# A change to a kernel

A Trainium2 kernel in raw Bass. Each change is traced through the code before it is run; then its result is given, and at the end why.

## The inputs

From the reference program:

~~~python
D_MODEL = 1024
BATCH = 1
SEQ = 512
DEPTH = 2
CHUNK = 64
N_MEM = 256
SB_HEADS = 8
SB_HEAD_DIM = 64
SB_WIDTH = SB_HEADS * SB_HEAD_DIM
SB_BLOCK = 128
CV_WIDTH = D_MODEL // 2
CV_KERNEL = 31
SC_WIDTH = D_MODEL // 2
SC_KERNEL = 3
N_BRANCH = 3
OFF_SB = 0
OFF_CV = OFF_SB + 3 * SB_WIDTH
OFF_SC = OFF_CV + 2 * CV_WIDTH
OFF_GATE = OFF_SC + 3 * SC_WIDTH
IN_WIDTH = OFF_GATE + N_BRANCH * D_MODEL
XA_HEADS = 4
XA_HEAD_DIM = D_MODEL // XA_HEADS
PEER_HEADS = 8
N_KEYS = 128
N_EXPERTS = N_KEYS * N_KEYS
PEER_KEY_DIM = 128
PEER_TOPK = 16
PEER_BLOCK = 128
kernel_name = "hybrid_sb_conformer_shortconv_peer_block"
_drawn_inputs = setup_inputs
def setup_inputs(seed: int = 0) -> dict:
    key = jax.random.key(seed)
    ks = jax.random.split(key, 24)
    f32 = jnp.float32
    nrm = lambda k, shape, s: jax.random.normal(k, shape, f32) * s
    gain = lambda k, shape: 1.0 + 0.01 * jax.random.normal(k, shape, f32)
    L, D = DEPTH, D_MODEL
    return {
        "x": jax.random.normal(ks[0], (BATCH, SEQ, D), f32),
        "mem": jax.random.normal(ks[1], (BATCH, N_MEM, D), f32),
        "norm_mix_g": gain(ks[2], (L, D)),
        "w_in": nrm(ks[3], (L, D, IN_WIDTH), D ** -0.5),
        "conv_dw_w": nrm(ks[4], (L, CV_KERNEL, CV_WIDTH), CV_KERNEL ** -0.5),
        "conv_dw_b": nrm(ks[5], (L, CV_WIDTH), 0.01),
        "conv_ln_g": gain(ks[6], (L, CV_WIDTH)),
        "conv_ln_b": nrm(ks[7], (L, CV_WIDTH), 0.01),
        "sc_w": nrm(ks[8], (L, SC_KERNEL, SC_WIDTH), SC_KERNEL ** -0.5),
        "w_branch": nrm(ks[9], (L, N_BRANCH, SB_WIDTH, D), SB_WIDTH ** -0.5),
        "b_gate": nrm(ks[10], (L, N_BRANCH * D), 0.01),
        "w_out": nrm(ks[11], (L, D, D), D ** -0.5),
        "norm_xa_g": gain(ks[12], (L, D)),
        "norm_mem_g": gain(ks[13], (L, D)),
        "xa_wq": nrm(ks[14], (L, D, D), D ** -0.5),
        "xa_wkv": nrm(ks[15], (L, D, 2 * D), D ** -0.5),
        "xa_wo": nrm(ks[16], (L, D, D), D ** -0.5),
        "norm_ffn_g": gain(ks[17], (L, D)),
        "peer_wq": nrm(ks[18], (L, D, PEER_HEADS * 2 * PEER_KEY_DIM), D ** -0.5),
        "peer_keys": nrm(ks[19], (L, PEER_HEADS, 2, N_KEYS, PEER_KEY_DIM), PEER_KEY_DIM ** -0.5),
        "peer_u": nrm(ks[20], (L, N_EXPERTS, D), D ** -0.5),
        "peer_v": nrm(ks[21], (L, N_EXPERTS, D), PEER_HEADS ** -0.5),
        "final_g": gain(ks[22], (D,)),
    }
def setup_inputs(seed=0):
    import zlib
    import numpy as np
    out = dict(_drawn_inputs(seed))
    spreads = {}
    factors = {'conv_ln_g': 3.082,
     'conv_ln_b': 3.306,
     'b_gate': 3.616,
     'norm_xa_g': 5.547,
     'norm_mem_g': 4.755,
     'final_g': 31.926,
     'norm_ffn_g': 3.615}
    for name, (base, spread) in spreads.items():
        noise = np.random.default_rng([zlib.crc32(name.encode()), seed]).standard_normal(out[name].shape)
        drawn = base * np.exp(spread * noise) if base else spread * noise
        out[name] = __import__('jax').numpy.asarray(drawn.astype(out[name].dtype))
    for name, factor in factors.items():
        out[name] = (out[name] * factor).astype(out[name].dtype)
    return out
~~~

## The kernel

This version passes the check below. Parts that the changes do not touch are left out, as marked.

~~~python
from contextlib import ExitStack
import concourse.bass as bass
from concourse import mybir
P = 128
T = 512
D = 1024
KC = D // P
LAYERS = 2
TB = T // P
N_MEM = 256
MB = N_MEM // P
SB_TILES = 4
# ... lines 13 to 17 left out
PH = 8
LISTS = 2 * PH
NK = 128
TOPK = 16
SEL = PH * TOPK
# ... lines 23 to 27 left out
    PAR[_n] = PAR_COLS
    PAR_COLS += _c
GT = P
DT = T - GT
DB = DT // P
FRONT = 12 + 8 + 12
BACK = 8 + 16 + 8 + 8 + 16
GATES = 3 * KC
PAIRS = NK // 2
# ... lines 37 to 48 stand in the diff
SELS = (SEL - SEL_EARLY) // (PAIRS // STEPS)
assert SEL_EARLY % GB == 0 and SELS % GB == 0
USES = FIRST + 4 * PAIRS // 4
G1 = FRONT // 4 + KC
ROUNDED = [KC - 1 + 7 + USES - FIRST] * 3 + [7 + USES - FIRST]
STREAM = 4 * PAIRS
HROWS = 16
ROUNDS = 2 * KC
F32 = mybir.dt.float32
# ... lines 58 to 63 left out
ZW = [T - P * sb for sb in range(TB)]
ZO = [0, 512, 1024, 896]
ZCOLS = sum(ZW)
CONSTS = ("ident", "ones", "negones", "tri", "iota", "negmask", "iota16")
def build_trunk(nc, xT, memT, par_d, const_d, front_d, gates_d, branch_d, back_d, keys_d, expert_d, up_rows, down_rows, outT):
    gate_d = nc.dram_tensor("gate_table", (DB * GROUPS, P, NK, 16), F32, kind="Internal").ap()
    early_d = nc.dram_tensor("early_gelu", (2 * EARLY, P, DT), F32, kind="Internal").ap()
    ctx = ExitStack()
    with ctx:
# ... lines 73 to 97 left out
        E = region(24 * T * 4)
# ... lines 99 to 114 left out
        vtok = place("vtok", F + 24576, [TB, T], F32)
# ... lines 116 to 123 left out
        S = E + 65536 + 4096
# ... lines 125 to 133 left out
        gidx = place("gidx", E + 65536, [SEL], U32)
        gsel = place("gsel", E + 65536 + 512, [SEL], F32)
# ... lines 136 to 139 left out
        picks2 = (place("picks0", S, [SEL], F32), place("picks1", S + 3584, [SEL], F32))
        pick_i = place("pick_i", S + 512, [SEL], U32)
        rank = place("rank", S + 1024, [2, SEL], U32)
        eidx = place("eidx", S + 2048, [3, SEL], F32)
# ... lines 144 to 175 left out
        base_col = small[:, 60:61]
# ... lines 177 to 209 left out
        pick_diff, pick_exp, pick_ready, selT_done, selT_ready = (
            sem(n) for n in ("pick_diff", "pick_exp", "pick_ready", "selT_done", "selT_ready"))
# ... lines 212 to 217 left out
        gt_loaded = [sem(f"gt_loaded{k}") for k in range(2)]
        act_loaded = [sem(f"act_loaded{k}") for k in range(2)]
        xt_turned, xtok_hi, gidx_ready = sem("xt_turned"), sem("xtok_hi"), sem("gidx_ready")
# ... lines 221 to 229 left out
        def _(sp_):
# ... lines 231 to 238 left out
            with eng.Fori(0, LAYERS) as L:
# ... lines 240 to 250 left out
                XB = (BACK - LISTS) // 4
# ... lines 252 to 254 left out
                for s in range(4):
                    feed(s, L, G1 + XB, L * BACK + (s + BACK - LISTS), back_d)
# ... lines 257 to 259 left out
                with eng.Fori(1, LISTS // 4) as i:
                    for s in range(4):
                        feed(s, L, i + (G1 + XB), L * BACK + i * 4 + (s + BACK - LISTS), back_d)
                def stream(n):
                    feed(n % 4, L, FIRST + n // 4, L * STREAM + n, expert_d)
                def store_early(i):
                    for m in range(2):
                        eng.wait_ge(early_ready[m], L * EARLY + (i + 1))
                        eng.dma_start(early_d[2 * i + m], early(i, m)).then_inc(early_stored[2 * (i % 2) + m], 16)
                def store_gates(y):
                    eng.wait_ge(g_copied, L * (DB * P // 4) + (4 * y + 4))
                    eng.dma_start(gate_d[y], gbuf[:, y % 2, :, :]).then_inc(g_stored[y % 2], 16)
                for n in range(4):
                    stream(n)
                for i in range(EARLY):
                    for m in range(2):
                        stream(2 * i + 4 + m)
# ... lines 277 to 283 stand in the diff
                    eng.wait_ge(early_stored[s], (L + 1) * (EARLY // 2 * 16))
                eng.nop(nofuse=True)
                with eng.Fori(0, PAIRS // 2 - 1) as k:
                    for s in range(4):
                        feed(s, L, k + (FIRST + PAIRS // 2 + 1), L * STREAM + k * 4 + (2 * PAIRS + 4 + s), expert_d)
            eng.wait_ge(out_ready, KC)
            eng.dma_start(outT, h[:, :, :]).then_inc(out_stored, 16)
            eng.wait_ge(out_stored, 16)
        @block.gpsimd
        def _(pool):
# ... lines 294 to 302 left out
            def low(s, L, count):
                a, b = SLOT[s], SLOT[s] + 1024
                pool.wait_ge(rounded[s], L * ROUNDED[s] + count)
                eng.tensor_tensor(wlo[:, a:b], raw[:, a:b], whi[:, a:b].bitcast(F32), ALU.subtract).then_inc(split[s], 1)
            def lows(L, n, done):
                with pool.Fori(0, n) as i:
                    for s in range(4):
                        low(s, L, i + ((KC - 1 if s < 3 else 0) + done + 1))
            with pool.Fori(0, LAYERS) as L:
# ... lines 312 to 317 left out
                with pool.Fori(1, KC) as i:
                    for s in range(3):
                        low(s, L, i)
# ... lines 321 to 329 left out
                def up_row(e):
                    if e >= GB:
                        pool.wait_ge(dot_done, L * SEL + (e - GB + 1))
                    pool.nop(nofuse=True)
                    eng.indirect_dma_start(ubuf[:, e % GB, :, :].rearrange("p a b -> p (a b)"), None, up_rows,
                                           bass.IndirectOffsetOnAxis(ap=gidx[:, e:e + 1], axis=0)).then_inc(u_loaded[e % GB], 16)
                def down_row(e):
                    if e >= GB:
                        pool.wait_ge(axpy_done, L * SEL + (e - GB + 1))
                    pool.nop(nofuse=True)
                    eng.indirect_dma_start(vbuf[:, e % GB, :, :].rearrange("p a b -> p (a b)"), None, down_rows,
                                           bass.IndirectOffsetOnAxis(ap=gidx[:, e:e + 1], axis=0)).then_inc(v_loaded[e % GB], 16)
                pool.wait_ge(gidx_ready, L + 1)
                for e in range(GB):
                    up_row(e)
# ... lines 345 to 351 stand in the diff
                            up_row(e + GB)
                    for e in old:
                        if e + GB < SEL:
                            down_row(e + GB)
                    old = new
        @block.scalar
        def _(act):
            A = nc.scalar.activation
# ... lines 360 to 362 left out
            def round_panel(s, L, use):
                act.wait_ge(loaded[s], (L * USES + use + 1) * 16)
                A(whi[:, SLOT[s]:SLOT[s] + 1024], raw[:, SLOT[s]:SLOT[s] + 1024], ACT.Copy).then_inc(rounded[s], 1)
            def norm(L, k, src, w, hi, final=None):
                for c in range(KC):
# ... lines 368 to 371 left out
                    A(sq[:, c % 2, 0:w], src(c), ACT.Square).then_inc(sq_ready, 1)
                act.wait_ge(sq_used, L * NORMS + (k + 1) * KC)
                A(std[:, 0:w], ps[:, 7, 0:w], ACT.Sqrt, scale=1.0 / D, bias=eps6).then_inc(std_ready, 1)
                for c in range(KC if hi is not None else 0):
                    act.wait_ge(xf_ready, L * NORMS + k * KC + c + 1)
                    A(hi[:, c, :], xf[:, c % 2, 0:w], ACT.Copy).then_inc(xhi_ready, 1)
            def load_gates(j, q, y0=0, y1=DB * GROUPS):
                at = act.snap(j * (2 * STEPS) + QUAD * q)
                act.dma_start(gtile[q % 2][:, y0:y1, :, :], gate_d[y0:y1, :, bass.ds(at, QUAD), :].rearrange("h p a t -> p h a t")).then_inc(gt_loaded[q % 2], 16)
            def gates_stored(L, n):
                for s in range(2):
                    act.wait_ge(g_stored[s], (L * (DB * GROUPS // 2) + n) * 16)
                act.nop(nofuse=True)
# ... lines 385 to 389 left out
            with act.Fori(0, LAYERS) as L:
                act.wait_ge(par_loaded, (L + 1) * 16)
                norm(L, 0, lambda c: h[:, c, :], T, xhi, L * KC)
                for i in range(12):
                    panel(i % 4, L, i // 4)
                    A((qT, kT, vT)[i // 4][:, i % 4, :], ps[:, i % 4, :], ACT.Copy, scale=0.125 if i < 4 else 1.0).then_inc(qkv_copied, 1)
                for b in range(TB):
                    act.wait_ge(vt_done, L * TB + b + 1)
                    A(vtok[:, b, :], ps[:, 4 + b, :], ACT.Copy).then_inc(vt_copied, 1)
                def cv(ct):
# ... lines 400 to 402 left out
                    A(xf[:, ct % 2, :], ps[:, n % 4, :], ACT.Sigmoid).then_inc(cv_sig, 1)
                def sc_copy(ct):
# ... lines 405 to 407 left out
                    A(sc_c[:, :], ps[:, n % 4, :], ACT.Copy).then_inc(sc_copied, 1)
                def sc_hi(ct):
                    act.wait_ge(sc_y, L * SB_TILES + ct + 1)
                    A(bhi[:, 8 + ct, :], yt[:, ct % 2, :], ACT.Copy).then_inc(shi_ready, 1)
                for hd in range(SB_HEADS):
                    n = L * SB_HEADS + hd + 1
                    act.wait_ge(z_done, n)
                    A(soft[:, :], zps[:, 0:ZCOLS], ACT.Abs)
                    act.drain()
                    A(soft[:, :], soft[:, :], ACT.Exp, scale=-1.0)
                    act.drain()
                    A(soft[:, :], soft[:, :], ACT.Ln, bias=1.0).then_inc(ln_ready, 1)
                    act.wait_ge(c_done, n)
                    A(soft[:, :], zps[:, 0:ZCOLS], ACT.Exp).then_inc(a_ready, 1)
# ... lines 422 to 427 left out
                    if hd % 2:
                        act.wait_ge(y_done, n)
                        A(bhi[:, hd // 2, :], ps[:, 7, :], ACT.Copy).then_inc(yhi_ready, 1)
# ... lines 431 to 433 left out
                for ct in range(SB_TILES):
# ... lines 435 to 437 left out
                    A(sq[:, ct % 2, :], conv[:, ct, :], ACT.Square).then_inc(dsq_ready, 1)
                act.wait_ge(var_done, (L + 1) * SB_TILES)
                A(std[:, :], ps[:, 7, :], ACT.Sqrt, scale=1.0 / (SB_TILES * P), bias=eps5).then_inc(ln_std, 1)
                for ct in range(SB_TILES):
# ... lines 442 to 444 left out
                    A(bhi[:, 4 + ct, :], conv[:, ct, :], ACT.Copy).then_inc(chi_ready, 1)
                for dt in range(KC):
                    act.wait_ge(mlo_ready, L * KC + dt)
                    for b in range(3):
                        panel(b, L, FRONT // 4 + dt)
                        A(sg[:, b, :], ps[:, b if dt else GATE_BANK0[b], :], ACT.Sigmoid, bias=pc("bg", b * KC + dt)).then_inc(gate_sig, 1)
# ... lines 451 to 458 left out
                for i in range(16):
                    panel(i % 4, L, base + i // 4)
                    A((xkT if i < 8 else xvT)[:, i % 8, :], ps[:, i % 8, 0:N_MEM], ACT.Copy).then_inc(kv_copied, 1)
                    if i >= 8:
                        round_panel(i % 4, L, base + i // 4 + 1)
                def xq_copy(i):
                    panel(i % 4, L, base + 4 + i // 4)
                    A(xqT[:, i, :], ps[:, 2 + i % 2, :], ACT.Copy, scale=XA_DH ** -0.5).then_inc(xq_copied, 1)
                    round_panel(i % 4, L, base + 4 + i // 4 + 1)
                def xv_copy():
                    for m in range(MB):
                        act.wait_ge(xvt_done, L * MB + m + 1)
                        A(xv[:, m, :], ps[:, 4 + 2 * m:6 + 2 * m, :].rearrange("p a b -> p (a b)"), ACT.Copy).then_inc(xvt_copied, 1)
                def xs_exps(hd):
                    act.wait_ge(xs_neg, L * XA_HEADS + hd + 1)
                    for tb in range(TB):
                        a = 8 + 4 * (hd % 2) + tb
                        A(prob[:, hd % 2, tb * N_MEM:(tb + 1) * N_MEM],
                          ps[:, tb // 2, (tb % 2) * N_MEM:(tb % 2 + 1) * N_MEM],
                          ACT.Exp, bias=small[:, a:a + 1], accum_out=small[:, a + 8:a + 9]).then_inc(xs_exp, 1)
                def xt_copies(hd):
                    act.wait_ge(xo_done, L * (XA_HEADS * 2) + hd * 2)
                    for m in range(MB):
                        act.wait_ge(xt_done, L * (XA_HEADS * MB) + hd * MB + m + 1)
                        A(probT[:, m, :], ps[:, 4 + m, :], ACT.Copy).then_inc(xt_copied, 1)
                def xo_copies(hd):
                    for c in range(2):
                        act.wait_ge(xo_done, L * (XA_HEADS * 2) + hd * 2 + c + 1)
                        A(ohi[:, 2 * hd + c, :], ps[:, 6 + c, :], ACT.Copy).then_inc(xohi_ready, 1)
# ... lines 488 to 510 left out
                for l in range(LISTS):
                    panel(l % 4, L, base + 8 + l // 4)
                    if l >= 2:
                        act.wait_ge(score_done, L * LISTS + l - 1)
                    A(pqT[:, l % 2, :], ps[:, l % 4, :], ACT.Copy).then_inc(pq_copied, 1)
                    round_panel(l % 4, L, base + 8 + l // 4 + 1)
                act.wait_ge(xt_turned, L * 2 + 1)
                A(xtok, ps[:, 0:2, :].rearrange("p a (b n) -> p (a b) n", n=GT), ACT.Copy).then_inc(xtok_hi, 1)
                def early_pair(i, sels=()):
                    for m in range(2):
                        if m:
                            for e in sels:
                                coef(e)
                        n = 2 * i + m
                        panel(n % 4, L, FIRST + n // 4)
                        act.wait_ge(early_stored[n % 4], (L * (EARLY // 2) + i // 2) * 16)
# ... lines 527 to 534 stand in the diff
                def row_copies(b, k):
                    y = b * GROUPS + k // 2
                    if k % 2 == 0:
                        act.wait_ge(g_stored[y % 2], (L * (DB * GROUPS // 2) + y // 2) * 16)
                    for q in range(2 * k, 2 * k + 2):
                        act.wait_ge(rows_free, (L * DB + b) * P + (4 * q + 4 + HROWS))
                        A(gbuf[:, y % 2, :, 4 * (q % 4):4 * (q % 4) + 4], ps[:, q % 4, :].rearrange("p (t n) -> p n t", t=4), ACT.Copy).then_inc(g_copied, 1)
                def shares(b, k):
                    act.wait_ge(hot_ready, L * (DB * HALVES) + b * HALVES + k + 1)
                    for t in range(8 * k, 8 * k + 8):
                        A(onehot1[:, t % HROWS, :], onehot1[:, t % HROWS, :], ACT.Copy, scale=selT[:, 2, t:t + 1]).then_inc(rows_ready, 1)
                def coef(e, j=0):
                    act.wait_ge(dot_done, L * SEL + j * SELS + (e + 1))
                    A(gelu_col(e), dot_col(e), ACT.Gelu)
# ... lines 549 to 591 stand in the diff
                        for m in range(2):
                            s = 2 * (r % 2) + m
                            if not (first and r < 2):
                                panel(s, L, j * (STEPS // 2) + (FIRST + PAIRS // 2 + r // 2 - 1))
                                round_panel(s, L, j * (STEPS // 2) + (FIRST + PAIRS // 2 + r // 2))
                        act.wait_ge(w_ready, L * PAIRS + j * STEPS + (r + 1))
                        A(eh[:, r % 2, :, :], weighted[:, :, :], ACT.Copy).then_inc(eh_ready, 1)
                        if first and r == 2:
                            for m in range(4):
                                act.wait_ge(early_stored[m], (L + 1) * (EARLY // 2 * 16))
# ... lines 602 to 604 left out
                        if r % 4 == 3 and (not last or r + 5 < STEPS):
                            load_gates(j, r // 4 + 2)
                        while e < SEL_EARLY + SELS * (r + 1) // STEPS:
# ... lines 608 to 610 left out
                with act.Fori(1, PAIRS // STEPS - 1) as j:
                    steps(j, False, False)
                steps(L * 0 + (PAIRS // STEPS - 1), False, True)
                for half in range(2):
                    for tb in range(2):
                        act.wait_ge(down_done, L * (2 * DB - 1) + half * DB + tb + 1)
                        A(accd[:, tb, half * T:(half + 1) * T], ps[:, acc_bank(tb, half), :], ACT.Copy).then_inc(acc_out, 1)
            norm(LAYERS, 0, lambda c: h[:, c, :], T, None, LAYERS * KC)
        @block.vector
        def _(dve):
            V = nc.vector
            TT, TS, STT = V.tensor_tensor, V.tensor_scalar, V.scalar_tensor_tensor
# ... lines 623 to 625 left out
            def low(n):
                s = n % 4
                a = SLOT[s]
                dve.wait_ge(rounded[s], L * ROUNDED[s] + ((KC - 1 if s < 3 else 0) + 7 + n // 4 + 1))
                TT(wlo[:, a:a + 1024], raw[:, a:a + 1024], whi[:, a:a + 1024].bitcast(F32), ALU.subtract).then_inc(split[s], 1)
# ... lines 631 to 633 left out
            def norm(L, k, src, w, g, lo, hi):
# ... lines 635 to 637 left out
                def low(c):
                    dve.wait_ge(xhi_ready, L * NORMS + k * KC + c + 1)
                    TT(lo[:, c, :], xf[:, c % 2, 0:w], hi[:, c, :].bitcast(F32), ALU.subtract).then_inc(xlo_ready, 1)
                for c in range(KC):
                    if c >= 2:
                        drain()
                    STT(out=xf[:, c % 2, 0:w], in0=src(c), scalar=pc(g, c), in1=std[:, 0:w], op0=ALU.mult, op1=ALU.mult).then_inc(xf_ready, 1)
                    if c:
                        low(c - 1)
                low(KC - 1)
# ... lines 648 to 652 left out
            V.memset(base_col, 0.0)
# ... lines 654 to 658 left out
            with dve.Fori(0, LAYERS) as L:
# ... lines 660 to 665 left out
                def cv(ct):
                    dve.wait_ge(cv_sig, L * SB_TILES + ct + 1)
                    TT(upad[:, ct, 30:30 + T], ps[:, (2 * ct) % 4, :], xf[:, ct % 2, :], ALU.mult).then_inc(cv_u, 1)
# ... lines 669 to 678 left out
                def sc(ct):
# ... lines 680 to 682 left out
                    TT(cpad[:, 2:2 + T], ps[:, x0 % 4, :], sc_c[:, :], ALU.mult).then_inc(sc_cx, 1)
# ... lines 684 to 689 left out
                    TT(yt[:, ct % 2, :], ps[:, b0 % 4, :], sc_o[:, :], ALU.mult).then_inc(sc_y, 1)
# ... lines 691 to 693 left out
                for hd in range(SB_HEADS):
                    dve.wait_ge(ln_ready, L * SB_HEADS + hd + 1)
                    STT(out=sp[:, :], in0=zps[:, 0:ZCOLS], scalar=0.0, in1=soft[:, :], op0=ALU.max, op1=ALU.add).then_inc(sp_ready, 1)
# ... lines 697 to 716 left out
                for ct in range(SB_TILES):
                    STT(out=conv[:, ct, :], in0=ps[:, 6, :], scalar=-1.0 / (SB_TILES * P), in1=conv[:, ct, :],
                        op0=ALU.mult, op1=ALU.add).then_inc(dev_ready, 1)
# ... lines 720 to 722 left out
                for ct in range(SB_TILES):
                    TT(conv[:, ct, :], conv[:, ct, :], std[:, :], ALU.mult).then_inc(ln_scaled, 1)
# ... lines 725 to 728 left out
                def merge(dt, order, last, bank=(3, 4, 5)):
                    for n, b in enumerate(order):
# ... lines 731 to 735 left out
                        TT(sg[:, b, :], ps[:, bank[b], :], sg[:, b, :], ALU.mult).then_inc(br_used, 1)
                        if n:
                            drain()
                            TT(sg[:, 0, :], sg[:, 0, :], sg[:, b, :], ALU.add)
# ... lines 740 to 747 left out
                def residual(use, part=range(KC)):
                    for i in part:
                        panel(i % 4, L, use + i // 4)
                        TT(h[:, i, :], h[:, i, :], ps[:, i % 4, :], ALU.add).then_inc(h_ready, 1)
# ... lines 752 to 757 left out
                def softmax(hd):
# ... lines 759 to 762 left out
                    TS(small[:, a:a + 4], small[:, a + 16:a + 20], -1.0, None, ALU.mult).then_inc(xs_neg, 1)
                    dve.wait_ge(xs_exp, (L * XA_HEADS + hd + 1) * TB)
                    V.reciprocal(small[:, a + 24:a + 28], small[:, a + 8:a + 12])
                    drain()
                    for tb in range(TB):
                        TS(prob[:, hd % 2, tb * N_MEM:(tb + 1) * N_MEM], prob[:, hd % 2, tb * N_MEM:(tb + 1) * N_MEM],
                           small[:, a + 24 + tb:a + 25 + tb], None, ALU.mult).then_inc(xs_norm, 1)
                for hd in range(XA_HEADS + 1):
                    if hd < XA_HEADS:
                        softmax(hd)
                    if hd:
                        for c in range(2 * hd - 2, 2 * hd):
                            dve.wait_ge(xohi_ready, L * KC + c + 1)
                            TT(olo[:, c, :], ps[:, 6 + c % 2, :], ohi[:, c, :].bitcast(F32), ALU.subtract).then_inc(xolo_ready, 1)
# ... lines 777 to 783 stand in the diff
                        a, z = slice(hd * TOPK, hd * TOPK + 8), slice(hd * TOPK + 8, (hd + 1) * TOPK)
                        c3 = cand[:, hd, :].rearrange("p (i j) -> p i j", i=TOPK)
                        TT(c3, vals[:, t, 2 * hd, :].unsqueeze(2).to_broadcast([P, TOPK, TOPK]),
                           vals[:, t, 2 * hd + 1, :].unsqueeze(1).to_broadcast([P, TOPK, TOPK]), ALU.add)
                        drain()
                        V.max(picks[:, a], cand[:, hd, :])
                        drain()
                        V.max_index(pick_i[:, a], picks[:, a], cand[:, hd, :])
                        V.match_replace(cand[:, hd, :], picks[:, a], cand[:, hd, :], NEG)
                        drain()
                        V.max(picks[:, z], cand[:, hd, :])
                        drain()
                        V.max_index(pick_i[:, z], picks[:, z], cand[:, hd, :])
                        return
                    two = slice(k // 4 * 2 * TOPK, (k // 4 * 2 + 2) * TOPK)
                    l4 = lookup[:, :, :, :].rearrange("p q (h k) j -> p q h k j", h=2)
                    i4 = inds[:, t, k // 4 * 4:k // 4 * 4 + 4, :].rearrange("p (h q) j -> p q h j", q=2)
                    def chosen(q):
                        TT(l4[:, q], l4[:, q], i4[:, q].unsqueeze(2).to_broadcast([P, 2, TOPK, TOPK]), ALU.mult)
                    if k % 4 == 2:
                        TS(rank[:, 0, two], pick_i[:, two], 4, None, ALU.logical_shift_right)
                        TS(rank[:, 1, two], pick_i[:, two], TOPK - 1, None, ALU.bitwise_and)
                        drain()
                        TT(lookup[:, :, :, :], rank[:, :, two].unsqueeze(3).to_broadcast([P, 2, 2 * TOPK, TOPK]),
                           cst("iota16", TOPK).unsqueeze(1).unsqueeze(1).to_broadcast([P, 2, 2 * TOPK, TOPK]), ALU.is_equal)
                        drain()
                        chosen(0)
                    else:
                        chosen(1)
# ... lines 813 to 825 stand in the diff
                    drain()
                    return TT(out.rearrange("p (h k) -> p h k", k=TOPK), p3,
                              small[:, 40:48].unsqueeze(2).to_broadcast([P, PH, TOPK]), ALU.mult)
                for l in range(LISTS):
                    hold(score_done, L * LISTS + l + 1)
                    scores = [ps[:, 4 + l % 4, tb * NK:(tb + 1) * NK] for tb in range(TB)]
                    for tb in range(TB):
                        V.max(vals[:, tb, l, 0:8], scores[tb])
                    drain()
                    for tb in range(TB):
                        V.match_replace(rest[:, tb, :], vals[:, tb, l, 0:8], scores[tb], NEG)
                    for tb in range(TB):
                        V.max_index(inds[:, tb, l, 0:8], vals[:, tb, l, 0:8], scores[tb]).then_inc(score_used, 1)
                    drain()
                    for tb in range(TB):
                        V.max(vals[:, tb, l, 8:16], rest[:, tb, :])
                    drain()
                    for tb in range(TB):
                        V.max_index(inds[:, tb, l, 8:16], vals[:, tb, l, 8:16], rest[:, tb, :])
# ... lines 845 to 852 stand in the diff
                                           op0=ALU.mult, op1=ALU.add, accum_out=dot_col(e)).then_inc(dot_done, 1)
                def axpy(e):
# ... lines 855 to 885 stand in the diff
                    for q, hot in ((1, onehot2), (0, onehot1)):
                        ins = TT(hot[:, at:at + 8, :], selT[:, q, 8 * k:8 * k + 8].unsqueeze(2).to_broadcast([P, 8, NK]),
                                 cst("iota").unsqueeze(1).to_broadcast([P, 8, NK]), ALU.is_equal)
                    ins.then_inc(hot_ready, 1)
                def axpys(sels):
                    for n, x in enumerate(sels):
# ... lines 892 to 898 stand in the diff
                    low(2 * i + 1)
                    hold(selT_ready, L * DB + b + 1)
                    for k in range(HALVES):
# ... lines 902 to 927 stand in the diff
                    hold(early_stored[m], (L + 1) * (EARLY // 2 * 16))
                for r in range(PAIRS):
                    k, q = r % 2, r // 4 % 2
                    drain()
                    dve.wait_ge(act_loaded[k], (L * (PAIRS // 2) + r // 2 + 1) * 16)
                    dve.wait_ge(gt_loaded[q], (L * (PAIRS // 8 + 2 * (1 - q)) + (2 * (1 - q) + r // 8 + 1)) * 16)
                    TT(by_group(weighted[:, :, :]), by_group(act_e[:, k, :, :]),
                       gtile[q][:, :, 2 * (r % 4):2 * (r % 4) + 2, :].rearrange("p h m t -> p m h t"), ALU.mult).then_inc(w_ready, 1)
                    new = range(e, SEL_EARLY + (SEL - SEL_EARLY) * (r + 1) // PAIRS)
                    for x in new:
                        dot(x)
                    low(2 * PAIRS + 2 * r)
                    dve.wait_ge(eh_ready, L * PAIRS + r + 1)
                    TT(el[:, k, :, :], weighted[:, :, :], eh[:, k, :, :].bitcast(F32), ALU.subtract).then_inc(el_ready, 1)
                    low(2 * PAIRS + 2 * r + 1)
                    axpys(old)
                    old, e = new, new.stop
                drain()
                axpys(old)
                for half in range(2):
                    if half:
                        panel(3, L, USES - 1)
                    else:
                        dve.wait_ge(down_done, L * (2 * DB - 1) + 3)
                    V.tensor_copy(accd[:, 2, half * T:(half + 1) * T], ps[:, acc_bank(2, half), :]).then_inc(acc_out2, 1)
                for c in range(KC):
                    dve.wait_ge(acc_turned, L * KC + c + 1)
                    TT(h[:, c, :], h[:, c, :], ps[:, OUT_BANK[c], :], ALU.add).then_inc(h_final, 1)
# ... lines 956 to 958 left out
            for c in range(KC):
                STT(out=h[:, c, :], in0=h[:, c, :], scalar=pc("fin_g", c), in1=std[:, :], op0=ALU.mult, op1=ALU.mult).then_inc(out_ready, 1)
        @block.tensor
        def _(pe):
# ... lines 963 to 982 left out
            with pe.Fori(0, LAYERS) as L:
# ... lines 984 to 991 left out
                for b in range(TB):
# ... lines 993 to 995 left out
                pe.wait_ge(vt_copied, (L + 1) * TB)
# ... lines 997 to 1085 left out
                def xa_scores(hd):
                    pe.wait_ge(xs_exp, (L * XA_HEADS + hd) * TB)
# ... lines 1088 to 1093 left out
                def xa_turn(hd):
                    pe.wait_ge(xs_norm, (L * XA_HEADS + hd + 1) * TB)
# ... lines 1096 to 1154 left out
                def query(l):
                    if l >= 4:
                        pe.wait_ge(pq_copied, L * LISTS + l - 3)
                    linear(l % 4, L, G1 + 10 + l // 4, ps[:, l % 4, :], xhi, xlo, each=None if l else (xlo_ready, L * NORMS + 3 * KC))
                def score(l):
                    pe.wait_ge(pq_copied, L * LISTS + l + 1)
                    if l >= 4:
                        pe.wait_ge(score_used, (L * LISTS + l - 3) * TB)
                    for tb in range(TB):
                        ins = MM(ps[:, 4 + l % 4, tb * NK:(tb + 1) * NK], pqT[:, l % 2, tb * P:(tb + 1) * P], keys[:, l, :], start=True, stop=True)
                    ins.then_inc(score_done, 1)
                query(0)
                for l in range(1, LISTS):
                    query(l)
                    score(l - 1)
                score(LISTS - 1)
# ... lines 1171 to 1174 left out
                def early_pair(i, parity, use):
                    for m in range(2):
                        pe.wait_ge(early_ready[m], L * EARLY + i)
                        linear(2 * parity + m, L, FIRST + use, ps[:, 4 + m, 0:DT], xhi, xlo, t0=GT)
                def turn(t):
                    pe.wait_ge(pick_ready, L * DB + t)
                    for q in range(3):
                        ins = TR(ps[:, 6, q * P:(q + 1) * P], eidx[:, q, :], cst("ident"))
                    ins.then_inc(selT_done, 1)
                pe.wait_ge(score_used, L * (LISTS * TB) + (LISTS - 2) * TB)
                pe.nop(nofuse=True)
                with pe.Fori(0, LEAD // 2 - 1) as i:
                    for k in range(2):
                        early_pair(i * 2 + k, k, i)
                early_pair(LEAD - 2, 0, LEAD // 2 - 1)
                turn(1)
                early_pair(LEAD - 1, 1, LEAD // 2 - 1)
                for b in range(DB):
                    at = LEAD + b * BLOCK
                    with pe.Fori(0, GROUPS) as g:
                        for half in range(2):
                            early_pair(g * 2 + (at + half), (at + half) % 2, g + (at + half) // 2)
                            for k in range(8 * half, 8 * half + 8):
                                if k == 0:
                                    pe.wait_ge(g_copied, (L * DB + b) * (P // 4) + g * 4)
                                pe.wait_ge(rows_ready, (L * DB + b) * P + g * 16 + (k + 1))
                                MM(ps[:, k // 4, (k % 4) * NK:(k % 4 + 1) * NK], onehot2[:, k % HROWS, :], onehot1[:, k % HROWS, :],
                                   start=True, stop=True).then_inc(rows_free, 1)
# ... lines 1203 to 1209 stand in the diff
                pe.nop(nofuse=True)
                def down(r, parity, use, first=False, last=False):
                    pe.wait_ge(el_ready, L * PAIRS + r + 1)
                    for m in range(2):
                        s = 2 * parity + m
                        pe.wait_ge(split[s], L * USES + use + (FIRST + PAIRS // 2 + 1))
                        for half in range(2):
                            a = SLOT[s] + half * T
                            for tb in range(DB):
# ... lines 1219 to 1222 left out
                                if last and m and (half, tb) != (1, DB - 1):
# ... lines 1224 to 1227 left out
                with pe.Fori(1, PAIRS // 2 - 1) as j:
                    for k in range(2):
                        down(j * 2 + k, k, j)
                down(L * 0 + PAIRS - 2, 0, L * 0 + PAIRS // 2 - 1)
                down(L * 0 + PAIRS - 1, 1, L * 0 + PAIRS // 2 - 1, last=True)
                pe.wait_ge(axpy_done, (L + 1) * SEL)
                for c in range(KC):
# ... lines 1235 to 1239 left out
                    for t in range(TB):
# ... lines 1241 to 1243 left out
def kernel(**inputs):
# ... lines 1245 to 1247 left out
    a = {k: np.ascontiguousarray(v) for k, v in inputs.items()}
# ... lines 1249 to 1268 left out
    low = (i[:, None] >= i[None, :]).astype(np.float32)
    const = np.concatenate([
        np.eye(P, dtype=np.float32), np.ones((P, P), np.float32), -np.ones((P, P), np.float32),
        -low, np.tile(i, (P, 1)), low * np.float32(-1e30), np.tile(i[:TOPK], (P, 1))], axis=1)
    L = LAYERS
    u_v = rows(a["peer_u"].transpose(0, 2, 1)), a["peer_v"].reshape(L, NK, P, D)
# ... lines 1275 to 1299 left out
~~~

## The check

Each version is built for the chip and then run in the instruction-level simulator with its race detector on. The run must end, and the outputs must be finite and agree with the reference within bounds. A version can fail by a data race, a semaphore race, a deadlock, NaN or inf, wrong values, a read of memory that it has not written, or a refusal by the build. The simulator fills memory that was never written with NaN and refuses most reads of bytes that still belong to an earlier tile.

## Change 1, to the kernel above

~~~diff
--- before.py
+++ after.py
@@ -37,12 +37,18 @@
 FIRST = FRONT // 4 + KC + BACK // 4
 GROUPS = P // 16
 HALVES = 2 * GROUPS
-LEAD = 12
+LEAD = 6
 BLOCK = HALVES + 1
 EARLY = PAIRS
-assert LEAD + DB * BLOCK + 1 == EARLY
-SELS_OF = (1, 1, 2)
-SEL_EARLY = sum(SELS_OF) * HALVES
+TRAIL = EARLY - LEAD - DB * BLOCK
+assert LEAD % 2 == 0 and TRAIL > 0
+def spread(n, items):
+    return [n * (k + 1) // items - n * k // items for k in range(items)]
+SELS_OF = [0] * 10 + [1] * 6 + spread(22, HALVES) + spread(26, HALVES) + spread(10, TRAIL + 1)
+SEL_EARLY = sum(SELS_OF)
+FIRST_SEL = [sum(SELS_OF[:k]) for k in range(len(SELS_OF) + 1)]
+SLOT_OF = (0, 1, 1, 0)
+TURN_OF = (1, 0, 2, 3)
 GB = 4
 QUAD = 8
 STEPS = 16
@@ -277,7 +283,7 @@
                     if i:
                         store_early(i - 1)
                     b, k = divmod(i - LEAD - 3, BLOCK)
-                    if i >= LEAD + 3 and k < HALVES and k % 2 == 0:
+                    if i >= LEAD + 3 and b < DB and k < HALVES and k % 2 == 0:
                         store_gates(b * GROUPS + k // 2)
                 store_early(EARLY - 1)
                 for s in range(4):
@@ -345,7 +351,7 @@
                 for e in range(GB):
                     down_row(e)
                 old = range(0)
-                for count in [n for n in SELS_OF for _ in range(HALVES)] + [(SEL - SEL_EARLY) // PAIRS] * PAIRS + [0]:
+                for count in SELS_OF + [(SEL - SEL_EARLY) // PAIRS] * PAIRS + [0]:
                     new = range(old.stop, old.stop + count)
                     for e in new:
                         if e + GB < SEL:
@@ -527,8 +533,8 @@
                         A(early(i, m), ps[:, 4 + m, 0:DT], ACT.Gelu).then_inc(early_ready[m], 1)
                         round_panel(n % 4, L, FIRST + n // 4 + 1)
                 def pick_weights(t):
-                    act.wait_ge(pick_diff, L * TB + t + 1)
-                    A(picks2[t % 2][:, :], picks2[t % 2][:, :], ACT.Exp).then_inc(pick_exp, 1)
+                    act.wait_ge(pick_diff, L * TB + TURN_OF.index(t) + 1)
+                    A(picks2[SLOT_OF[t]][:, :], picks2[SLOT_OF[t]][:, :], ACT.Exp).then_inc(pick_exp, 1)
                 def pick_turn(t):
                     act.wait_ge(selT_done, L * DB + t)
                     A(selT[:, :, :].rearrange("p a b -> p (a b)"), ps[:, 6, 0:3 * P], ACT.Copy).then_inc(selT_ready, 1)
@@ -549,43 +555,42 @@
                     act.drain()
                     at = act.snap(j * SELS + (L * 0 + e))
                     A(coef_col(e), gelu_col(e), ACT.Copy, scale=gsel[:, bass.ds(at, 1)]).then_inc(coef_ready, 1)
+                def sels(item):
+                    return range(FIRST_SEL[item], FIRST_SEL[item + 1])
                 for i in range(LEAD):
                     early_pair(i)
-                    if i == 2 or i == LEAD - 3:
-                        pick_weights(int(i > 2))
+                    if i == LEAD - 3:
+                        pick_weights(1)
                     if i == LEAD - 2:
                         pick_turn(1)
-                e = 0
                 for b in range(DB):
                     i = LEAD + b * BLOCK
                     shares(b, 0)
-                    for _ in range(SELS_OF[b]):
+                    for e in sels(b * HALVES):
                         coef(e)
-                        e += 1
                     for k in range(HALVES):
-                        new = range(e, e + SELS_OF[b]) if k + 1 < HALVES else range(e, e)
-                        early_pair(i + k, new)
-                        e = new.stop
+                        early_pair(i + k, sels(b * HALVES + k + 1) if k + 1 < HALVES else ())
                         row_copies(b, k)
                         if k + 1 < HALVES:
                             shares(b, k + 1)
+                        if b == 0 and k == 8:
+                            pick_weights(0)
                         if k == HALVES - 2 and b + 1 < DB:
                             pick_weights(b + 2)
                         if b == DB - 1 and k == 4:
                             gates_stored(L, 8)
                             load_gates(L * 0, 0, 0, 16)
-                    early_pair(i + HALVES)
                     if b + 1 < DB:
+                        early_pair(i + HALVES)
                         pick_turn(b + 2)
-                    else:
-                        gates_stored(L, 11)
-                        load_gates(L * 0, 0, 16, 22)
+                for k in range(TRAIL + 1):
+                    early_pair(EARLY - TRAIL - 1 + k, sels(DB * HALVES + k))
+                    if k == 1:
                         gates_stored(L, 12)
-                        load_gates(L * 0, 0, 22, 24)
+                        load_gates(L * 0, 0, 16, 24)
                         load_acts(L * 0, 0)
                         load_gates(L * 0, 1)
                         load_acts(L * 0, 1)
-                        early_pair(i + HALVES + 1)
                 def steps(j, first, last):
                     e = SEL_EARLY
                     for r in range(STEPS):
@@ -777,7 +782,7 @@
                 residual(FRONT // 4 + KC + 8)
                 norm(L, 3, lambda c: h[:, c, :], T, "ffn_g", xlo, xhi)
                 def pick(t, k):
-                    picks = picks2[t % 2]
+                    picks = picks2[SLOT_OF[t]]
                     drain()
                     if k % 4 < 2:
                         hd = k // 4 * 2 + k % 4
@@ -813,13 +818,13 @@
                         drain()
                         V.tensor_reduce(eidx[:, 0:2, two], lookup[:, :, :, :], AX.X, ALU.add)
                 def pick_gaps(t):
-                    p3 = picks2[t % 2][:, :].rearrange("p (h k) -> p h k", k=TOPK)
+                    p3 = picks2[SLOT_OF[t]][:, :].rearrange("p (h k) -> p h k", k=TOPK)
                     V.tensor_copy(small[:, 40:48], p3[:, :, 0])
                     drain()
                     TT(p3, p3, small[:, 40:48].unsqueeze(2).to_broadcast([P, PH, TOPK]), ALU.subtract).then_inc(pick_diff, 1)
                 def pick_shares(t, out):
-                    p3 = picks2[t % 2][:, :].rearrange("p (h k) -> p h k", k=TOPK)
-                    dve.wait_ge(pick_exp, L * TB + t + 1)
+                    p3 = picks2[SLOT_OF[t]][:, :].rearrange("p (h k) -> p h k", k=TOPK)
+                    dve.wait_ge(pick_exp, L * TB + TURN_OF.index(t) + 1)
                     V.tensor_reduce(small[:, 48:56], p3, AX.X, ALU.add)
                     drain()
                     V.reciprocal(small[:, 40:48], small[:, 48:56])
@@ -845,8 +850,6 @@
                     if l >= LISTS - 4:
                         low(l - (LISTS - 4))
                     drain()
-                    if 4 <= l < 12:
-                        pick(0, l - 4)
                 def dot(e):
                     dve.wait_ge(u_loaded[e % GB], (L * (SEL // GB) + e // GB + 1) * 16)
                     V.tensor_tensor_reduce(out=ubuf[:, e % GB, :, :], in0=ubuf[:, e % GB, :, :], in1=xtok, scale=1.0, scalar=0.0,
@@ -855,31 +858,29 @@
                     dve.wait_ge(v_loaded[e % GB], (L * (SEL // GB) + e // GB + 1) * 16)
                     dve.wait_ge(coef_ready, L * SEL + e + 1)
                     STT(out=acc, in0=vbuf[:, e % GB, :, :], scalar=coef_col(e), in1=acc, op0=ALU.mult, op1=ALU.add).then_inc(axpy_done, 1)
-                n = 0
-                for t, k in [(0, k) for k in range(LISTS // 2, HALVES)] + [(1, k) for k in range(HALVES)]:
-                    pick(t, k)
-                    n += 1
-                    if (t, k) == (0, HALVES - 1):
+                for k in range(HALVES):
+                    pick(1, k)
+                    if k == 3:
                         drain()
-                        STT(out=eidx[:, 2, :], in0=eidx[:, 0, :], scalar=float(NK), in1=eidx[:, 1, :], op0=ALU.mult, op1=ALU.add)
-                        pick_gaps(0)
-                        drain()
-                        TS(gidx[:, :], eidx[:, 2, :], base_col, None, ALU.add).then_inc(gidx_ready, 1)
-                        drain()
-                        TS(base_col, base_col, float(NK * NK), None, ALU.add)
                         dve.wait_ge(xtok_hi, L + 1)
                         dve.wait_ge(xt_turned, L * 2 + 2)
                         TT(xtok, xtok, ps[:, 2:4, :].rearrange("p a (b n) -> p (a b) n", n=GT), ALU.add)
                         V.memset(acc, 0.0)
-                    if (t, k) == (1, HALVES - 1):
+                    if k == HALVES - 1:
                         drain()
                         pick_gaps(1)
-                    if n * (LEAD - 2) // 24 > (n - 1) * (LEAD - 2) // 24:
-                        low(2 * (n * (LEAD - 2) // 24 + 1))
-                        low(2 * (n * (LEAD - 2) // 24 + 1) + 1)
-                    if n == 12:
-                        pick_shares(0, gsel[:, :])
+                    if (k + 1) * (LEAD - 2) // HALVES > k * (LEAD - 2) // HALVES:
+                        low(2 * ((k + 1) * (LEAD - 2) // HALVES + 1))
+                        low(2 * ((k + 1) * (LEAD - 2) // HALVES + 1) + 1)
                 pick_shares(1, eidx[:, 2, :]).then_inc(pick_ready, 1)
+                def row_numbers():
+                    drain()
+                    STT(out=eidx[:, 2, :], in0=eidx[:, 0, :], scalar=float(NK), in1=eidx[:, 1, :], op0=ALU.mult, op1=ALU.add)
+                    pick_gaps(0)
+                    drain()
+                    TS(gidx[:, :], eidx[:, 2, :], base_col, None, ALU.add).then_inc(gidx_ready, 1)
+                    drain()
+                    TS(base_col, base_col, float(NK * NK), None, ALU.add)
                 def onehots(b, k):
                     at = 8 * k % HROWS
                     dve.wait_ge(rows_free, (L * DB + b) * P + (8 * k + 8))
@@ -892,7 +893,8 @@
                         if n:
                             drain()
                         axpy(x)
-                e, old = 0, range(0)
+                PIECES = ([(0, k) for k in range(HALVES)] + [(2, k) for k in range(HALVES)], [(3, k) for k in range(HALVES)], [])
+                old = range(0)
                 for b in range(DB):
                     i = LEAD + b * BLOCK
                     low(2 * i)
@@ -902,26 +904,37 @@
                         if k:
                             low(2 * (i + k))
                         onehots(b, k)
-                        new = range(e, e + SELS_OF[b])
+                        new = range(FIRST_SEL[b * HALVES + k], FIRST_SEL[b * HALVES + k + 1])
                         for x in new:
                             dot(x)
                         if k:
                             low(2 * (i + k) + 1)
                         axpys(old)
-                        old, e = new, new.stop
-                        if b + 1 < DB:
-                            pick(b + 2, k)
-                        else:
-                            drain()
+                        old = new
+                        n = len(PIECES[b]) // HALVES
+                        for t, p in PIECES[b][n * k:n * (k + 1)]:
+                            pick(t, p)
+                            if (t, p) == (0, HALVES - 1):
+                                row_numbers()
+                        if b == 0 and k == 9:
+                            pick_shares(0, gsel[:, :])
+                        drain()
                     if b + 1 < DB:
-                        drain()
                         pick_gaps(b + 2)
-                    low(2 * (i + HALVES))
-                    low(2 * (i + HALVES) + 1)
-                    if b + 1 < DB:
+                        low(2 * (i + HALVES))
+                        low(2 * (i + HALVES) + 1)
                         pick_shares(b + 2, eidx[:, 2, :]).then_inc(pick_ready, 1)
-                for m in range(2):
-                    low(2 * (EARLY - 1) + m)
+                for k in range(TRAIL + 1):
+                    i = EARLY - TRAIL - 1 + k
+                    new = range(FIRST_SEL[DB * HALVES + k], FIRST_SEL[DB * HALVES + k + 1])
+                    low(2 * i)
+                    for x in new:
+                        dot(x)
+                    low(2 * i + 1)
+                    axpys(old)
+                    old = new
+                    drain()
+                e = SEL_EARLY
                 def by_group(x):
                     return x.rearrange("p m (h t) -> p m h t", t=16)
                 for m in range(2):
@@ -1203,7 +1216,8 @@
                     early_pair(at + HALVES, at % 2, (at + HALVES) // 2)
                     if b + 1 < DB:
                         turn(b + 2)
-                early_pair(EARLY - 1, 1, EARLY // 2 - 1)
+                for i in range(EARLY - TRAIL, EARLY):
+                    early_pair(i, i % 2, i // 2)
                 pe.wait_ge(g_copied, (L + 1) * (DB * P // 4))
                 for m in range(2):
                     pe.wait_ge(early_ready[m], (L + 1) * EARLY)
~~~

### Trace

1. The hunks in order.
- Constants: `LEAD` 12 to 6, new `TRAIL`, list `SELS_OF`, `FIRST_SEL`, `SLOT_OF`, `TURN_OF`.
- Sync: `b < DB` guards `store_gates`.
- Pool: row counts come from `SELS_OF`.
- Scalar: `pick_weights` waits on `pick_diff` by turn and takes its slot of `picks2` from `SLOT_OF`; the early loop is rescheduled with a trailing loop; loads of `gtile[0]` (semaphore `gt_loaded[0]`) are regrouped.
- Vector: `pick`, `pick_gaps`, `pick_shares` use the new slots; `pick(0, ...)` leaves the score loop for block 0; `row_numbers` writes `eidx`, `gidx`, `base_col`; dots and axpys follow `FIRST_SEL`; a trailing loop of lows is added.
- Tensor: `TRAIL` trailing early pairs on banks 4 and 5.

2. Constants. `PAIRS` = 64, `HALVES` = 16, `BLOCK` = 17, `DB` = 3, so `TRAIL` = 64 - 6 - 51 = 7. `SELS_OF` has 16 + 16 + 16 + 8 = 56 items with sum 6 + 22 + 26 + 10 = 64. `SEL_EARLY` stays 64 and `SELS` = 64 // 4 = 16, so both asserts hold. The largest `FIRST_SEL` index used is 48 + 7 + 1 = 56, and the list has 57 entries.

3. Does sync still store every gate block? The last `y` = 23 needs b = 2, k = 14, at i = 6 + 3 + 34 + 14 = 57. At i = 63, divmod(54, 17) gives (3, 3), and the guard skips it. All 24 stores are issued, 12 on each `g_stored`.

4. Does the lead supply its splits? Lows 0 to 3 come from the score loop. `(k + 1) * 4 // 16` rises at k = 3, 7, 11, 15, giving pairs 2, 3, 4, 5. Block 0 then starts with low(12), which is pair 6. Tensor runs pairs 0 to 3 in its Fori (two trips), 4, `turn(1)`, 5. Scalar's `pick_weights(1)` after pair 3 waits for `pick_gaps(1)`, which Vector issues at k = 15 before low(10). Pair 4 only needs the lows of k = 11. No cycle appears here.

5. Can `pick(0, ...)` in block 0 destroy `eidx` before `turn(1)` reads it? `hold(selT_ready, L * DB + b + 1)` stands before the block loop; Scalar raises `selT_ready` only after `selT_done` from the transposes. That wait protects the reads.

6. Turns and slots. `TURN_OF.index` gives 1 for t = 1, 2 for t = 0, then 3 and 4. Vector issues gaps in that order: lead, block 0 at k = 7 (pieces 14 and 15), end of block 0, end of block 1. At k = 9 `pick_shares(0, gsel)` needs `pick_exp` 2; Scalar reaches `pick_weights(0)` after `shares(0, 9)`, which needs `onehots(0, 9)`, issued earlier in k = 9. t = 2 takes slot 1 from k = 8, after `pick_shares(1)`; t = 3 takes slot 0 in block 1, after `pick_shares(0)`. These orders agree.

7. Are `gidx` and `gsel` written before use? `row_numbers` drains, forms `eidx[:, 2, :]`, drains again, writes `gidx` and raises `gidx_ready` at k = 7. Pool waits on it before any row. The first dot is item 10, after the write of `gsel` at k = 9, with drains between, and `coef(0)` waits on `dot_done`. The Vector page denies that a same-engine read-after-write is safe by itself, so the drains in `row_numbers` matter; they are present.

8. Row rings of four. An item holds at most 2 selections, so row x is requested at the item of x - 4, at least two items earlier. Pool's order, up for new and then down for old, mirrors Vector's dots then axpys. The first zero items are harmless, and `old` carries from block 2 into the trailing loop.

9. Scalar's trailing loop. At k = 1 it has finished `early_pair(57)` and runs `gates_stored(L, 12)`. Sync stores y = 23 in iteration 57, after `store_early(56)`; `row_copies(2, 15)` is already done, so `g_copied` is 96. That wait can be met.

10. Now `gt_loaded[0]`. Each `load_gates` call issues one DMA with `.then_inc(gt_loaded[q % 2], 16)`. Before the change, the initial load of slot 0 was three calls: rows 0 to 16, 16 to 22 and 22 to 24, hence 48. After it there are two: `load_gates(L * 0, 0, 0, 16)` at b = 2, k = 4, and `load_gates(L * 0, 0, 16, 24)` at k == 1, hence 32. The call `load_gates(L * 0, 1)` raises `gt_loaded[1]` instead.

11. Does the consumer follow? Vector's printed wait is outside every hunk: `(L * (PAIRS // 8 + 2 * (1 - q)) + (2 * (1 - q) + r // 8 + 1)) * 16`. At L = 0, r = 0, q = 0 this is (0 + 2 + 0 + 1) * 16 = 48. The constant 2 stands for the two extra pieces of the earlier three-part load. Only 32 will have been posted.

12. Could a later load supply the missing 16? The next slot 0 load is `load_gates(j, r // 4 + 2)` at r % 4 == 3, so r = 3 with argument 2. Before it, at r = 0, Scalar executes `act.wait_ge(w_ready, L * PAIRS + j * STEPS + (r + 1))`, that is 1. `w_ready` is raised by the Vector multiply into `weighted`, which comes after the wait for 48. Scalar therefore waits for Vector and Vector for a load that Scalar has not issued. The body of `load_acts` is left out, but Vector counts the activation loads separately on `act_loaded`, and no printed line outside `load_gates` raises `gt_loaded`.

13. Slot 1 for comparison: at r = 4, q = 1 and the wait is 16, met by its one load. That point is never reached.

14. Remaining place: Tensor's trailing pairs 57 to 63 use parity i % 2 and use i // 2, matching lows 114 to 127 in Vector's trailing loop. They finish. Afterwards `down(0)` waits on `el_ready`, which follows `w_ready`, so Tensor stops as well; Pool stops on `dot_done` for selection 64.

15. Weighing. The early phase traces cleanly in the printed lines. The fault of steps 10 to 12 is certain on every schedule in layer 0, since the count is fixed at 32 against 48. No data race or bad value was found before it. The forecast is that the run stops at the first step of the second half, with Vector waiting on `gt_loaded[0]` and Scalar on `w_ready`.

Verdict before the run: it deadlocks (chance of passing: 3 in 100).

### Result

The version deadlocked.

~~~text
DeadlockException: Deadlock detected!
simulate(): machine quiescent with 7 timeline(s) still parked — deadlock:
  Core 0: DVE waits for ACT, ACT waits for DVE.
  The program has branches, so an instruction said to be still to come may never run.
  Core 0: DVE is stuck at I-11209 (TensorTensor, kernel.py:947): gt_loaded0 (Sem197) is 32 and must be >= 48. ACT I-6296 (DMACopy, kernel.py:386) adds 16 on each pass of its loop, and ACT is stuck in that loop at I-6930; 6 more instructions would add to it.
  Core 0: ACT is stuck at I-6930 (Activation, kernel.py:603): w_ready (Sem194) is 0 and must be >= 1. DVE I-11209 (TensorTensor, kernel.py:947) would add 1, but DVE is stuck at it; 63 more instructions would add to it.
  Core 0: PL is stuck at I-3083 (EventSemaphore, just before kernel.py:340): dot_done (Sem212) is 64 and must be >= 65. DVE I-18127 (ISA, kernel.py:855) adds 1 on each pass of its loop, and DVE is stuck in that loop at I-11209; 127 more instructions would add to it.
  Core 0: PE is stuck at I-17361 (RegisterAlu, just before kernel.py:1235): el_ready (Sem196) is 0 and must be >= 1. DVE I-11223 (TensorTensor, kernel.py:954) would add 1, but comes 7 instructions after I-11209, where DVE is stuck; 63 more instructions would add to it.
  Core 0: SP is stuck at I-17869 (FusedRegOps, just before kernel.py:244): split0 (Sem108) is 62 and must be >= 63. PL I-2073 (TensorTensor, kernel.py:308) adds 1 on each pass of its loop, and PL is stuck in that loop at I-3083; 70 more instructions would add to it.
~~~

## Trying a fix

Steps 10 to 12 found this fault. The message's 32 on gt_loaded0 is the two regrouped loads, and 48 is the printed wait that still counts two extra pieces. The repair must count one extra piece, both within a layer and per layer; restoring a third load would undo the regrouping.

~~~diff
--- before.py
+++ after.py
@@ -944,5 +944,5 @@
                     drain()
                     dve.wait_ge(act_loaded[k], (L * (PAIRS // 2) + r // 2 + 1) * 16)
-                    dve.wait_ge(gt_loaded[q], (L * (PAIRS // 8 + 2 * (1 - q)) + (2 * (1 - q) + r // 8 + 1)) * 16)
+                    dve.wait_ge(gt_loaded[q], (L * (PAIRS // 8 + (1 - q)) + ((1 - q) + r // 8 + 1)) * 16)
                     TT(by_group(weighted[:, :, :]), by_group(act_e[:, k, :, :]),
                        gtile[q][:, :, 2 * (r % 4):2 * (r % 4) + 2, :].rearrange("p h m t -> p m h t"), ALU.mult).then_inc(w_ready, 1)
~~~

The first wait asks for 32, which the two loads supply. Slot 0 gets 2 + 7 = 9 increments of 16 per layer, matching `PAIRS // 8 + 1`; slot 1 keeps 8. Later loads follow `w_ready`, so they cannot fill an earlier count. The remaining risk is a fault in the second half or in layer 1, neither of which has run yet, but the selection counts handed over at 64 agree on Pool, Scalar and Vector, so a pass is likely. Chance of passing: 87 in 100.

The patched version passed the check.

The run bears out the corrected count for both layers in the simulator; the patched version was not run on a chip. The patch cures the fault: the multiply waits for exactly the two initial loads, and the per-layer term follows. It adds no order and gives up neither overlap nor any part of the change. A third call in Scalar's trailing loop could have restored the count, but would undo the regrouping.

## Why change 1 failed

The deciding rule, from the code, is that a wait must not exceed what can be posted before it. Before the change three initial calls filled slot 0, so the constant in Vector's wait, and its twin in the per-layer term, were exact in both layers.

A chip would hang too, as the Trainium skill's page "Debugging Trainium Hangs" lists unsatisfiable semaphore waits as a cause (not run).

The trace in hindsight. The forecast was right, and by the real cause; steps 10 to 12 decided it. The message also bears out step 14's stops of Pool and Tensor.

One detail of step 6 is wrong: `TURN_OF.index` gives 0 for t = 1, 1 for t = 0, then 2 and 3, and the waits add 1, so the 1 to 4 it lists are the wait values and its conclusion stands.

Step 12 leaned on the left-out body of `load_acts`; the reading in the message confirms that nothing else had added to `gt_loaded0` by then. The failing run reached the second half of layer 0, so the early schedule of steps 3 to 9 ended without a stop, and the patched version passed with it unchanged.

To carry over. When a change merges or splits the DMAs that fill one buffer, recount the increments on its semaphore and compare them with every wait on it, the per-layer term included, even where the wait stands outside the diff.
